# A change to a kernel

A Trainium2 kernel in raw Bass. Each change is traced through the code before it is run; then its result is given, and at the end why.

## The inputs

From the reference program:

~~~python
D_MODEL = 2048
BATCH = 1
SEQ = 256
DEPTH = 2
N_MIXERS = 2
N_S5 = (DEPTH + 1) // 2
N_DSA = DEPTH // 2
S5_GROUP = 16
S5_GROUPS = D_MODEL // S5_GROUP
S5_STATE = 64
DT_MIN = 0.001
DT_MAX = 0.1
N_HEADS = 16
HEAD_DIM = D_MODEL // N_HEADS
IDX_HEADS = 16
IDX_DIM = 64
TOPK_MAX = 256
Q_BLOCK = 128
ROPE_THETA = 10000.0
DSA_IN = 3 * D_MODEL + IDX_HEADS * IDX_DIM + IDX_HEADS + IDX_DIM
D_FF = ((8 * D_MODEL // 3 + 255) // 256) * 256
ALPHA = (2.0 * DEPTH) ** 0.25
BETA = (8.0 * DEPTH) ** -0.25
LN_EPS = 1e-5
kernel_name = "hybrid_s5_dsa_deepnorm_adaln"
_drawn_inputs = setup_inputs
def setup_inputs(seed: int = 0) -> dict:
    key = jax.random.key(seed)
    ks = jax.random.split(key, 24)
    f32 = jnp.float32
    D = D_MODEL
    def nrm(k, shape, scale):
        return jax.random.normal(k, shape, f32) * scale
    x = nrm(ks[0], (BATCH, SEQ, D), 1.0)
    c = nrm(ks[1], (BATCH, D), 1.0)
    positions = (jax.random.randint(ks[2], (BATCH, 1), 0, 4096) + jnp.arange(SEQ)[None, :]).astype(jnp.int32)
    ada_w = nrm(ks[3], (DEPTH, D, 6 * D), 0.1 * D ** -0.5)
    ada_b = nrm(ks[4], (DEPTH, 6 * D), 0.01)
    ln_g = 1.0 + nrm(ks[5], (DEPTH, 2, D), 0.02)
    ln_b = nrm(ks[6], (DEPTH, 2, D), 0.02)
    s5_in_w = nrm(ks[7], (N_S5, D, D), D ** -0.5)
    n_idx = jnp.arange(S5_STATE, dtype=f32)
    s5_a_re = -0.5 * jnp.exp(nrm(ks[8], (N_S5, S5_GROUPS, S5_STATE), 0.05))
    s5_a_im = math.pi * n_idx + nrm(ks[9], (N_S5, S5_GROUPS, S5_STATE), 0.05)
    s5_log_dt = jax.random.uniform(ks[10], (N_S5, S5_GROUPS), f32, math.log(DT_MIN), math.log(DT_MAX))
    s5_b_re = nrm(ks[11], (N_S5, S5_GROUPS, S5_STATE, S5_GROUP), (2 * S5_GROUP) ** -0.5)
    s5_b_im = nrm(ks[12], (N_S5, S5_GROUPS, S5_STATE, S5_GROUP), (2 * S5_GROUP) ** -0.5)
    s5_c_re = nrm(ks[13], (N_S5, S5_GROUPS, S5_GROUP, S5_STATE), S5_STATE ** -0.5)
    s5_c_im = nrm(ks[14], (N_S5, S5_GROUPS, S5_GROUP, S5_STATE), S5_STATE ** -0.5)
    s5_d = nrm(ks[15], (N_S5, D), 1.0)
    s5_glu_w = nrm(ks[16], (N_S5, D, 2 * D), D ** -0.5)
    s5_glu_w = s5_glu_w.at[:, :, :D].multiply(BETA)
    s5_glu_b = nrm(ks[17], (N_S5, 2 * D), 0.01)
    dsa_in_w = nrm(ks[18], (N_DSA, D, DSA_IN), D ** -0.5)
    dsa_out_w = nrm(ks[19], (N_DSA, D, D), BETA * D ** -0.5)
    ffn_w_in = nrm(ks[20], (DEPTH, D, 2 * D_FF), D ** -0.5)
    ffn_w_out = nrm(ks[21], (DEPTH, D_FF, D), BETA * D_FF ** -0.5)
    return {"x": x, "c": c, "positions": positions, "ada_w": ada_w, "ada_b": ada_b,
            "ln_g": ln_g, "ln_b": ln_b, "s5_in_w": s5_in_w, "s5_a_re": s5_a_re, "s5_a_im": s5_a_im,
            "s5_log_dt": s5_log_dt, "s5_b_re": s5_b_re, "s5_b_im": s5_b_im, "s5_c_re": s5_c_re,
            "s5_c_im": s5_c_im, "s5_d": s5_d, "s5_glu_w": s5_glu_w, "s5_glu_b": s5_glu_b,
            "dsa_in_w": dsa_in_w, "dsa_out_w": dsa_out_w, "ffn_w_in": ffn_w_in, "ffn_w_out": ffn_w_out}
def setup_inputs(seed=0):
    import zlib
    import numpy as np
    out = dict(_drawn_inputs(seed))
    spreads = {}
    factors = {'ada_b': 4.95,
     's5_a_re': 64.0,
     's5_a_im': 36.584,
     's5_log_dt': 37.856,
     's5_b_re': 48.496,
     's5_b_im': 51.208,
     's5_c_re': 49.584,
     's5_c_im': 49.576,
     's5_glu_b': 8.0}
    for name, (base, spread) in spreads.items():
        noise = np.random.default_rng([zlib.crc32(name.encode()), seed]).standard_normal(out[name].shape)
        drawn = base * np.exp(spread * noise) if base else spread * noise
        out[name] = __import__('jax').numpy.asarray(drawn.astype(out[name].dtype))
    for name, factor in factors.items():
        out[name] = (out[name] * factor).astype(out[name].dtype)
    return out
~~~

## The kernel

This version passes the check below. Parts that the changes do not touch are left out, as marked.

~~~python
from contextlib import ExitStack
import numpy as np
import concourse.bass as bass
from concourse import mybir
F32 = mybir.dt.float32
F32R = mybir.dt.float32r
I32 = mybir.dt.int32
ALU = mybir.AluOpType
ACT = mybir.ActivationFunctionType
AXX = mybir.AxisListType.X
ds = bass.ds
P = 128
SEQ = 256
TOK = SEQ // P
D = 2048
KT = D // P
DEPTH = 2
HEADS = 16
HD = D // HEADS
IDX_HEADS = 16
IDX_DIM = 64
TOPK = min(256, SEQ // 4)
D_FF = 5632
GROUPS = 128
GSIZE = 16
STATE = 64
ALPHA = (2.0 * DEPTH) ** 0.25
LN_EPS = 1e-5
# ... lines 29 to 34 stand in the diff
AW = 512
AU = D // P
VUNITS = HALVES * AU
FRONT = 2 * VUNITS
COLS = 5 * VUNITS
CRING = 8
MIXED = FRONT - AU
# ... lines 42 to 49 left out
CHUNKS = SEQ // 2
# ... lines 51 to 62 left out
def shape_constants():
    out = np.zeros((P, 98 + P), np.float32)
    for at, dim in ((0, HD), (HD // 2, IDX_DIM)):
# ... lines 66 to 72 left out
def build(nc, x, c, positions, ada_w, ada_b, ln_g, ln_b, s5_in_w, s5_a_re, s5_a_im, s5_log_dt, s5_b_re, s5_b_im,
          s5_c_re, s5_c_im, s5_d, s5_glu_w, s5_glu_b, dsa_in_w, dsa_out_w, ffn_w_in, ffn_w_out, consts, out):
    ctx = ExitStack()
    with ctx:
# ... lines 77 to 82 left out
        for name, size in (("xz", 16 * K), ("aT_hi", 16 * K), ("aT_lo", 16 * K), ("w_raw", 16 * K), ("w_hi", 16 * K),
                           ("w_lo", 16 * K), ("hT_hi", 16 * K), ("hT_lo", 16 * K), ("growA", 8 * K), ("growB", 8 * K),
# ... lines 85 to 89 left out
        ctx.enter_context(nc.sbuf_tensor("slab", [P, top[0] // 4], F32))
# ... lines 91 to 93 left out
        hT_hi = at("hT_hi", "hT_hi", [P, KT, SEQ], F32R)
        hT_lo = at("hT_lo", "hT_lo", [P, KT, SEQ], F32R)
        aT_hi = at("aT_hi", "aT_hi", [P, KT, SEQ], F32R)
        aT_lo = at("aT_lo", "aT_lo", [P, KT, SEQ], F32R)
        w_raw = at("w_raw", "w_raw", [P, RING, UK, NB])
        w_hi = at("w_hi", "w_hi", [P, RING, UK, NB], F32R)
        w_lo = at("w_lo", "w_lo", [P, RING, UK, NB], F32R)
        w_hi_more = at("w_hi_more", "uT", [P, RING, UK, NB], F32R)
        w_lo_more = at("w_lo_more", "ada_raw", [P, RING, UK, NB], F32R)
        last_row = at("last_row", "hT_hi", [P, 4, 2, NB])
# ... lines 104 to 129 left out
        soft = at("soft", "small", [P, 4, 4], plus=640)
# ... lines 131 to 183 left out
        qkT = at("qkT", "aT_hi", [P, 2 * HEADS, SEQ])
# ... lines 185 to 194 left out
        logit = at("logit", "stgA", [P, 4, SEQ])
        probT = at("probT", "stgB", [P, 2, SEQ])
        prob = [at("prob0", "stgB", [P, SEQ], plus=2 * K), at("prob1", "stgB", [P, SEQ], plus=3 * K),
                at("prob2", "phase", [P, SEQ], plus=2 * K), at("prob3", "sin", [P, SEQ])]
        PS = [ctx.enter_context(nc.psum_tensor("psA", [P, TOK, NB], F32)),
              ctx.enter_context(nc.psum_tensor("psB", [P, TOK, NB], F32))]
        T = ctx.enter_context(nc.psum_tensor("psT", [P, 2, NB], F32))
        M = ctx.enter_context(nc.psum_tensor("psM", [P, 2, NB], F32))
        keys = M[:, 0, SEQ:2 * SEQ].rearrange("p (t c) -> p t c", t=TOK)
        def sem(name):
            return ctx.enter_context(nc.semaphore(name))
        w_landed = [sem(f"w_landed{n}") for n in range(RING)]
        w_hi_ready, w_lo_ready, w_used = sem("w_hi_ready"), sem("w_lo_ready"), sem("w_used")
# ... lines 208 to 230 left out
        lg_read = sem("lg_read")
        lg_full, lg_ready, exp_done, p_ready, pT_full, pT_ready, o_full, o_hi, o_ready = (
            sem("lg_full"), sem("lg_ready"), sem("exp_done"), sem("p_ready"), sem("pT_full"), sem("pT_ready"),
            sem("o_full"), sem("o_hi"), sem("o_ready"))
# ... lines 235 to 249 left out
        for layer in range(DEPTH):
# ... lines 251 to 257 left out
            for part, n in enumerate(parts):
                ada = [[[(1, 4, 3)], [(0, 4, 8)], [(0, 3, 14)]], [[(1, 4, 24)], [], []]][layer][part]
                z_ada = [[[(0, 2, 6)], [(0, 2, 12)], []], [[(0, 1, 27)], [], []]][layer][part]
                runs += [Run("ff", n, ffn_w_in[layer], (done * NB, D_FF + done * NB), layer=layer, part=part, ada=ada,
                             before="ln" if part == 0 else None),
# ... lines 263 to 266 left out
        attn_out = next(r for r in runs if r.before == "attention")
        key_run = next(r for r in runs if r.kind == "ki")
        READ_AT, WEIGH_AT = 5, 7
        unit = turn = hs = aT_parts = norms = 0
        roped = 1
        use = [0, 0]
# ... lines 273 to 289 left out
        UNITS, TURNS, NORMS = unit, turn, norms
# ... lines 291 to 298 left out
        for r in runs:
            for i in range(r.n):
                for n in range(r.per):
# ... lines 302 to 305 left out
        def high(u):
            return w_hi[:, slots[u]] if slots[u] < RING else w_hi_more[:, slots[u] - RING]
        def low(u):
            return w_lo[:, slots[u]] if slots[u] < RING else w_lo_more[:, slots[u] - RING]
# ... lines 310 to 314 left out
        def filled_to(r):
            return r.unit + r.n * r.per if r is s5_in or splits_last(r) else UNITS
# ... lines 317 to 320 left out
        def not_gates(q):
            return sum(streamed(k)[3] is None for k in range(q))
        def ada_at(n, per):
            return [k for k in range(AU) if 1 + k * (per - 5) // AU == n]
        def ada_spread(r, i, n):
            c0, count, free = r.dense
            total = r.n * r.per - free
            return [divmod(e, AU) for e in range(count * AU) if e * total // (count * AU) == i * r.per + n]
        def ada_units(r, i, n):
# ... lines 330 to 332 left out
            return [(q, k) for k in ada_at(n, r.per)] if q is not None else []
        def ada_ended(r, i, n, later):
            if r.dense:
                at_ = i * r.per + n - later
                return [r.dense[0] + c for c, k in ada_spread(r, 0, at_) if k == AU - 1] if at_ >= 0 else []
            q = chunk_of(r, i)
            return [q] if q is not None and n == r.per - 5 + later else []
        def col_place(a):
            if a < FRONT:
                half, n = divmod(a, VUNITS)
                return n % 2, n // 2, half
            v, n = divmod(a, VUNITS)
            k, half = divmod(n, HALVES)
# ... lines 346 to 362 left out
        def heads_by(step):
            first = min(max(3 * (step - WEIGH_AT), 0), IDX_HEADS)
            second = min(max((5 * (step - WEIGH_AT - 11) + 1) // 2, 0), IDX_HEADS)
            return first + second
        def input_bank(n, g):
            if n > 4:
                q = 4 * (n - 4) + g
                return (PS[0], PS[1], T)[q // 2 % 3][:, q % 2]
            return (T, M)[g // 2][:, g % 2] if n % 2 else PS[g // 2][:, g % 2]
# ... lines 372 to 374 left out
            n = c - 1 + LEAD * half
            if n < LEAD:
                return 3 * n + 3
            if n < CHUNKS - 1:
                return 3 * LEAD + 6 * (n - LEAD) + 5 + half
            return 3 * LEAD + 6 * (CHUNKS - 1 - LEAD) + 3 * (n - CHUNKS + 2)
        def states_of(n, g):
# ... lines 382 to 392 stand in the diff
            if r is s5_in and i + s == 0:
                return r.unit + crossed.index((r.units - 1, 0)) + 1
            return r.unit + i * r.per + (s + 1) * r.units
        def cols(i, s):
            return slice(i * (2 * NB) + s * NB, i * (2 * NB) + s * NB + NB)
        block = ctx.enter_context(nc.Block())
        @block.sync
        def _(sp):
# ... lines 401 to 427 left out
            def w_unit(r, i, n):
                s, k = divmod(n, r.units)
                if r is s5_in and i == 0:
                    k, s = crossed[n]
                row = r.row + k * UK * P
                col = r.col[s] + i * r.step
                slot = (r.unit + i * r.per + n) % RING
                sp.dma_start(w_raw[:, slot, :, 0:r.width],
                             r.w[row:row + UK * P, col:col + r.width].rearrange("(k p) n -> p k n", p=P)
# ... lines 437 to 446 left out
            for n in range(8):
                if n < RING:
                    sp.wait_ge(col_used, MIXED - CRING + n + 1)
                else:
                    sp.wait_ge(w_lo_ready, n - RING + 1)
                w_unit(s5_in, 0, n)
                for a in range(MIXED + sum(beside[:max(0, n - 1)]), MIXED + sum(beside[:n])):
                    col_unit(a)
            for r in runs:
                if r is glu:
                    sp.wait_ge(w_lo_ready, glu.unit)
# ... lines 458 to 462 left out
                for i in range(r.n):
                    q = chunk_of(r, i)
                    for n in range(r.per):
                        u = r.unit + i * r.per + n
                        if r is glu and i == 0 and n < RING:
                            sp.wait_ge(col_used, glu_after(n))
                        elif r is glu and i == 0 and n == r.units - 1:
                            sp.wait_ge(w_lo_ready, u - RING + 2)
                        elif u >= 8 and not (r is glu and i == 0 and n == r.units):
                            sp.wait_ge(w_lo_ready, u - RING + 1)
                        if u >= 8:
                            w_unit(r, i, n)
                        if r.dense and i * r.per + n >= 2:
                            for q_, k in ada_units(r, 0, i * r.per + n - 2):
                                ada_unit(q_, k)
                        if q is not None:
                            first = r is glu and i == 0
                            if first and n == RING:
                                sp.wait_ge(y_full, len(PIECES))
                            if i == 1 and n == 0 and r.before == "ln":
                                sp.wait_ge(w_used, product(r, 0, 0))
# ... lines 484 to 495 left out
        def _(pool):
# ... lines 497 to 518 left out
            for r in runs:
# ... lines 520 to 532 left out
                if r.kind == "v":
# ... lines 534 to 536 left out
                    nc.gpsimd.affine_select(out=causal[:], in_=causal[:], compare_op=ALU.is_ge, fill=0.0, base=0,
                                            pattern=[[P, TOK], [-1, SEQ]], channel_multiplier=1).then_inc(constants, 1)
# ... lines 539 to 548 left out
            pool.wait_ge(w_used, runs[-1].unit)
# ... lines 550 to 555 left out
        def _(act):
            sent = [0]
            def hi_unit(u):
                act.wait_ge(w_landed[u % RING], (u // RING + 1) * 16)
                if tenants[u] >= 0:
                    act.wait_ge(w_used, tenants[u] + 1)
# ... lines 562 to 566 left out
                else:
                    nc.scalar.activation(high(u), w_raw[:, u % RING], ACT.Copy).then_inc(w_hi_ready, 1)
                sent[0] = u + 1
            def hi_to(place, most, end):
                for u in ready_at(sent[0], place, most, end):
                    hi_unit(u)
# ... lines 573 to 590 left out
            def read_row(half):
                act.wait_ge(col_used, (half + 1) * VUNITS)
                nc.scalar.activation(front_row[:, half], M[:, 0], ACT.Copy).then_inc(rows_read, 1)
# ... lines 594 to 603 left out
            def h_high(g):
                act.wait_ge(T_free, s5_in.hturn + g + 1)
                nc.scalar.activation(hT_hi[:, 4 * g:4 * g + 4], staged[g % 2][:], ACT.Copy).then_inc(h_hi, 1)
# ... lines 607 to 619 left out
            def half_h(r, t, g):
# ... lines 621 to 632 left out
                nc.scalar.activation(hT_hi[:, 4 * g:4 * g + 4, t * P:(t + 1) * P], h32, ACT.Copy).then_inc(h_hi, 1)
            def across(r):
                new = next_of(r)
                finish(r, r.n - 1, 0)
                end = r.unit + r.n * r.per
                hi_to(end - r.units, r.units, end)
# ... lines 639 to 642 left out
                u = new.unit
# ... lines 644 to 660 left out
                hi_to(u + new.units - 1, AHEAD, UNITS)
            def read_T(r, i, k, dst, hi=False):
                act.wait_ge(T_full, r.turn + i * r.turns + (k + 1))
                n = dst.shape[1] if len(dst.shape) > 2 else 1
                src = T[:].rearrange("p a (b t) -> p (a b) t", t=SEQ)
                src = src[:, 0:n] if len(dst.shape) > 2 else src[:, 0]
                ins = nc.scalar.activation(dst, src, ACT.Copy)
                ins.then_inc(T_hi if hi else T_free, 1)
# ... lines 669 to 672 left out
            def g_high(k):
                act.wait_ge(gelu_done, 2 + k // 4)
                nc.scalar.activation(hT_hi[:, 2 * k:2 * k + 2], uT[:, 2 * k:2 * k + 2], ACT.Copy).then_inc(g_hi, 1)
            def s5():
                act.wait_ge(w_used, glu.unit)
# ... lines 678 to 688 left out
                nc.scalar.activation(late_row[:, 0], M[:, 1], ACT.Copy).then_inc(rows_read, 1)
                for n in range(2):
                    hi_unit(glu.unit + n)
                act.wait_ge(col_used, glu_after(13))
                hi_unit(glu.unit + 2)
                act.wait_ge(col_used, 5 * VUNITS)
                nc.scalar.activation(late_row[:, 1], M[:, 0], ACT.Copy).then_inc(rows_read, 1)
# ... lines 696 to 699 left out
                hi_unit(glu.unit + 3)
# ... lines 701 to 703 left out
            def relu_heads(step):
                for n in range(heads_by(step), heads_by(step + 1)):
                    t, h = divmod(n, IDX_HEADS)
                    act.wait_ge(idx_full, n + 1)
                    if n >= 2:
                        act.wait_ge(idx_read, n - 1)
                    nc.scalar.activation(relu[:, n % 2, 0:(t + 1) * P], (T, M)[h // 2 % 2][:, h % 2, 0:(t + 1) * P],
# ... lines 711 to 724 stand in the diff
                        nc.scalar.activation(prob[a % 4][:, 0:N], logit[:, a % 4, 0:N], ACT.Exp, bias=soft[:, a % 4, 1:2],
# ... lines 726 to 732 stand in the diff
            def finish(r, i, s):
                if r.kind in ("u", "v") or (r.kind == "ff" and s == 0):
                    act.wait_ge(w_used, product(r, i, s))
                if r.kind == "u":
                    nc.scalar.activation(stg[s][:], PS[s][:], ACT.Copy).then_inc(ps_free[s], 1)
                if r.kind == "ff" and s == 0:
                    act.wait_ge(ps_free[1], r.use[1] + i)
                    nc.scalar.activation(stg[0][:], PS[0][:], ACT.Silu).then_inc(ps_free[0], 1)
# ... lines 741 to 743 left out
                if r.kind == "v":
                    nc.scalar.activation(v[:, :, cols(i, s)], PS[s][:], ACT.Copy).then_inc(ps_free[s], 1)
                if r.kind == "ki":
                    act.wait_ge(w_used, product(r, 0, 0))
                    nc.scalar.activation(kiT[0:r.width], M[0:r.width, 0, 0:SEQ], ACT.Copy).then_inc(key_raw, 1)
            def turned(r, i, s):
                if r.kind == "u":
                    read_T(r, i, s, uT[:, i * 8 + s * 4:i * 8 + s * 4 + 4])
                if r.kind == "rope":
                    read_T(r, i, s, qkT[:, i * 8 + s * 4:i * 8 + s * 4 + 4])
# ... lines 754 to 757 left out
                if r.kind == "ff" and s == 1:
                    read_T(r, i, 0, aT_hi[:, 4 * i:4 * i + 4], hi=True)
                if r.kind == "ki" and s == 0:
                    read_T(r, i, 0, kiT[:])
            for r in runs:
                if r.before == "s5":
                    s5()
                elif r.before == "attention":
                    attention()
                if r is s5_in:
                    act.wait_ge(dve_prep, 19)
                    hi_to(0, AHEAD, UNITS)
                    for n in range(r.per):
                        if n == 14:
                            finish(r, 0, 0)
                        hi_to(n, 2, UNITS)
# ... lines 774 to 778 left out
                for i in range(r is s5_in, r.n):
                    u = r.unit + i * r.per
                    last = closing(r, i)
                    for n in range(r.per):
                        if split(r, i, n // r.units):
                            continue
# ... lines 785 to 788 left out
                        hi_to(u + n, 2, filled_to(r))
# ... lines 790 to 793 left out
                        if r.kind == "v":
                            relu_heads(i * r.per + n)
# ... lines 796 to 803 left out
        def _(vec):
            V = nc.vector
            chain = [0]
            def link(ins):
                chain[0] += 1
                ins.then_inc(dve, 1)
                vec.wait_ge(dve, chain[0])
            sent = [0]
            def lo_unit(u):
                vec.wait_ge(w_hi_ready, u + 1)
                if key_run.unit <= u < key_run.unit + key_run.per:
                    part = (slice(None), slice(None), slice(0, key_run.width))
                    V.tensor_tensor(low(u)[part], w_raw[:, u % RING][part], high(u)[part].bitcast(F32), ALU.subtract
                                    ).then_inc(w_lo_ready, 1)
                else:
                    V.tensor_tensor(low(u), w_raw[:, u % RING], high(u).bitcast(F32), ALU.subtract).then_inc(w_lo_ready, 1)
                sent[0] = u + 1
            def lo_to(place, most, end):
                for u in ready_at(sent[0], place, most, end):
                    lo_unit(u)
# ... lines 824 to 993 left out
            def half_lo(r, t, g):
                vec.wait_ge(h_hi, r.h0 + 4 * t + g + 1)
                tok = slice(t * P, (t + 1) * P)
                V.tensor_tensor(hT_lo[:, 4 * g:4 * g + 4, tok], stg[g % 2][:, t].rearrange("p (b t) -> p b t", t=P),
                                hT_hi[:, 4 * g:4 * g + 4, tok].bitcast(F32), ALU.subtract).then_inc(h_ready, 1)
            def half_finish(r, norm, t):
                if t == 0:
                    vec.wait_ge(half_full, norm + 1)
                else:
                    vec.wait_ge(w_used, product(r, r.n - 1, 1))
# ... lines 1004 to 1115 left out
            def g_low(k):
                vec.wait_ge(g_hi, k + 1)
                V.tensor_tensor(hT_lo[:, 2 * k:2 * k + 2].rearrange("p a t -> p (a t)"), uT[:, 2 * k:2 * k + 2].rearrange("p a t -> p (a t)"),
                                hT_hi[:, 2 * k:2 * k + 2].rearrange("p a t -> p (a t)").bitcast(F32), ALU.subtract).then_inc(s5_done, 1)
            def s5():
# ... lines 1121 to 1148 left out
                lo_unit(glu.unit + 3)
                for k in range(4, 8):
                    g_low(k)
            def rope(r, i, s, heads, half, table):
                vec.wait_ge(w_used, product(r, i, s))
# ... lines 1154 to 1158 left out
                for t in range(TOK):
                    at0 = t * half + (0 if table == "h" else 2 * (HD // 2))
                    shape = [P, heads, 2, half]
                    cosb, sinb = (w[:, at0:at0 + half].unsqueeze(1).unsqueeze(1).to_broadcast(shape) for w in (cos_t, sin_t))
                    src = keys if r is key_run else PS[s]
# ... lines 1164 to 1181 left out
            def weigh(n):
                t, h = divmod(n, IDX_HEADS)
                N = (t + 1) * P
                vec.wait_ge(idx_relu, n + 1)
                if h == 0:
                    V.tensor_scalar(score[:, 0, 0:N], relu[:, n % 2, 0:N], wic[:, t, 0:1], None, ALU.mult).then_inc(idx_read, 1)
                else:
                    vec.wait_ge(idx_read, n)
                    V.scalar_tensor_tensor(out=score[:, 0, 0:N], in0=relu[:, n % 2, 0:N], scalar=wic[:, t, h:h + 1],
                                           in1=score[:, 0, 0:N], op0=ALU.mult, op1=ALU.add).then_inc(idx_read, 1)
            def hide_later(t):
                N = (t + 1) * P
                vec.wait_ge(idx_read, (t + 1) * IDX_HEADS)
                link(V.tensor_tensor(score[:, 1, 0:N], score[:, 0, 0:N], causal[:, t, 0:N], ALU.mult))
                link(V.tensor_tensor(score[:, 0, 0:N], score[:, 1, 0:N], off[:, t, 0:N], ALU.add))
            def take_best(t, first, end):
                N = (t + 1) * P
                for k in range(first, end):
                    a, b = k % 2, 1 - k % 2
                    link(V.max(best[:], score[:, a, 0:N]))
                    link(V.match_replace(score[:, b, 0:N], best[:], score[:, a, 0:N], TAKEN))
            def select(t):
                N = (t + 1) * P
                a = TOPK // 8 % 2
                link(V.tensor_scalar(score[:, 1 - a, 0:N], score[:, a, 0:N], (MASKED + TAKEN) / 2, None, ALU.is_le))
                link(V.tensor_tensor(score[:, a, 0:N], score[:, 1 - a, 0:N], causal[:, t, 0:N], ALU.mult))
                link(V.tensor_scalar(selb[:, t, 0:N], score[:, a, 0:N], -1.0, UNSEEN, ALU.add, ALU.mult))
# ... lines 1209 to 1224 left out
                if late == 0:
                    hide_later(1)
                if 1 <= late <= 6:
                    take_best(1, (4 * late - 2) // 3, (4 * late + 2) // 3)
                if late == 7:
                    select(1)
            def attention():
# ... lines 1232 to 1259 stand in the diff
                        V.reciprocal(soft[:, b % 4, 3:4], soft[:, b % 4, 2:3]).then_inc(dve, 1)
                        chain[0] += 1
# ... lines 1262 to 1272 stand in the diff
                o_lo(A // 4 - 1)
            def finish(r, i, s):
                full = r.use[s] + i + 1
                if r.kind == "z":
                    vec.wait_ge(w_used, product(r, i, s))
                    c = cols(i, s)
                    gate = 0 if r is attn_out else D
                    g = grow[:, gate + i * (2 * NB) + s * NB:gate + i * (2 * NB) + s * NB + NB].unsqueeze(1).to_broadcast([P, TOK, NB])
                    V.tensor_tensor(stg[s][:], PS[s][:], g, ALU.mult).then_inc(ps_free[s], 1)
# ... lines 1282 to 1287 left out
                if r.kind == "glu":
                    vec.wait_ge(w_used, product(r, i, s))
                    if s == 0:
                        vec.wait_ge(glub_landed, i * 32 + 32)
                    V.tensor_tensor(stg[s][:], PS[s][:], glub[:, s].unsqueeze(1).to_broadcast([P, TOK, NB]), ALU.add
# ... lines 1293 to 1301 left out
                if r.kind == "ff" and s == 1:
                    vec.wait_ge(ps_free[0], r.use[0] + i + 1)
                    vec.wait_ge(w_used, product(r, i, 1))
                    V.tensor_tensor(stg[1][:], stg[0][:], PS[1][:], ALU.mult).then_inc(ps_free[1], 1)
# ... lines 1306 to 1314 left out
            for r in runs:
                if r.before == "s5":
                    s5()
                elif r.before == "attention":
                    attention()
                if r is s5_in:
# ... lines 1321 to 1323 left out
                    lo_to(0, AHEAD, UNITS)
                    for n in range(r.per):
                        lo_to(n, 2, UNITS)
# ... lines 1327 to 1333 left out
                for i in range(r is s5_in, r.n):
                    u = r.unit + i * r.per
                    last = closing(r, i)
                    for n in range(r.per):
                        if split(r, i, n // r.units):
                            continue
# ... lines 1340 to 1343 left out
                        lo_to(u + n, 2, filled_to(r))
                        if r.before == "ln" and i == 0 and n in (9, 11, 13, 15):
                            affine(r.norm, (n - 9) // 2, ALPHA)
                        if r is glu and i == 0 and n == 4:
                            add_columns(2, M[:, 1])
                            add_columns(3, M[:, 0])
                        for c, kk in ada_units(r, i, n):
                            ada_unit(c, kk)
# ... lines 1352 to 1365 left out
        def _(pe):
            MM = nc.tensor.matmul
# ... lines 1368 to 1486 left out
            def crossing():
                pe.wait_ge(act_prep, 29)
                for n in range(s5_in.per):
# ... lines 1490 to 1499 left out
                    pe.wait_ge(w_lo_ready, n + 1)
                    hi, lo = operands(s5_in, 0, s, k)
                    for t in range(TOK):
                        ins = products(s5_in, s, k, t, n, hi, lo)
                    ins.then_inc(w_used, 1)
            def inputs(n):
# ... lines 1506 to 1512 left out
                for f2 in range(2):
                    f = 2 * n + f2
                    for ri in range(2):
                        for d in range(2):
                            for g in range(4):
                                rows, c0 = slice(32 * g, 32 * g + 32), (2 * f2 + ri) * CHUNKS
                                ins = MM(input_bank(n, g)[:, c0 + d:c0 + CHUNKS], Btab[d][ri][rows, f, :],
                                         uT[rows, f, d:SEQ - d:2], start=f2 + ri + d == 0,
                                         stop=f2 + ri + d == 3, tile_position=(32 * g, 0))
                ins.then_inc(bu_full, 1)
            def outputs(n, between, pairs):
                half, c0 = PIECES[n]
                def place(f, d):
# ... lines 1526 to 1529 left out
                    return PS[f // 4][:, f // 2 % 2, at0:at0 + HALF]
                per = 4 if half else 2
                for f in range(8 * half, 8 * half + 8):
                    MM(place(f, 1), K0[:, f], uT[:, f, 2 * c0 + 1:2 * (c0 + HALF):2], start=n != 2 and f % per == 0, stop=False)
                pe.wait_ge(rec, rec_after(half, c0 + HALF - 1))
                for f in range(8 * half, 8 * half + 8):
                    for d in range(2):
                        for ri in range(2):
                            for g in range(4):
                                rows = slice(32 * g, 32 * g + 32)
                                ins = MM(place(f, d)[rows], Ctab[d][ri][:, f, rows], st[:, c0:c0 + HALF, half, g, ri, f % 8],
                                         start=False, stop=n > 0 and f % per == per - 1 and d + ri == 2)
# ... lines 1542 to 1545 left out
            def s5():
# ... lines 1547 to 1560 left out
                for j in range(4):
                    if j == 2:
                        pe.wait_ge(gate_done, 2)
                    MM(T[:, j % 2], ident[:, 32 * j:32 * j + 1].to_broadcast([P, P]), gate_row[:], start=True, stop=True
# ... lines 1565 to 1569 left out
            def scores(step):
                for n in range(heads_by(step + 1), heads_by(step + 2)):
                    t, h = divmod(n, IDX_HEADS)
                    N = (t + 1) * P
                    if n == 0:
                        pe.wait_ge(T_free, attn_out.turn)
# ... lines 1576 to 1579 left out
                    MM((T, M)[h // 2 % 2][:, h % 2, 0:N], qiT[rows, h // 2, t * P:(t + 1) * P], kiT[rows, 0:N],
                       start=True, stop=True).then_inc(idx_full, 1)
            def key_products(k, u, hi, lo):
                for kk in range(UK):
                    kt = k * UK + kk
                    for m, (a_, b_) in enumerate(((hi, high(u)), (hi, low(u)), (lo, high(u)))):
                        ins = MM(M[0:key_run.width, 0, 0:SEQ], b_[:, kk, 0:key_run.width], a_[:, kt], start=kt == 0 and m == 0,
                                 stop=kt == KT - 1 and m == 2)
# ... lines 1588 to 1591 left out
                    ins = nc.tensor.transpose(keys[:, t, 0:key_run.width], kiT[0:key_run.width, t * P:(t + 1) * P],
                                              ident[0:key_run.width, 0:key_run.width])
                ins.then_inc(key_turned, 1)
            def attention():
                pe.wait_ge(ps_free[0], attn_out.use[0])
                pe.wait_ge(ps_free[1], attn_out.use[1])
                A = TOK * HEADS
# ... lines 1599 to 1610 stand in the diff
                    if 3 <= a < A + 3:
                        b = a - 3
# ... lines 1613 to 1632 stand in the diff
                    turn_T(r.turn + i * r.turns + (s + 1), [ready], lambda t, j: stg[s][:, t, j * P:(j + 1) * P])
                if r.kind == "ff" and s == 1:
                    turn_T(r.turn + i + 1, [(ps_free[1], r.use[1] + i + 1)], lambda t, j: stg[1][:, t, j * P:(j + 1) * P])
                if r.kind == "ki":
                    pe.wait_ge(rope_ready, r.roped + 1)
                    pe.wait_ge(T_free, r.turn)
                    for t in range(TOK):
                        ins = nc.tensor.transpose(T[:, 0, t * P:(t + 1) * P], stg[0][:, t, 0:P], ident[:])
                    ins.then_inc(T_full, 1)
            def operands(r, i, s, k, t=None):
                if r.kind == "z" and r.before is None:
                    pe.wait_ge(T_free, ff_turn + k // 2 + 1)
                    return aT_hi, aT_lo
# ... lines 1646 to 1652 stand in the diff
                    pe.wait_ge(h_ready, r.h0 + 4 * (TOK - 1 if t is None else t) + k // 2 + 1)
                return hT_hi, hT_lo
            def products(r, s, k, t, u, hi, lo):
                tok = slice(t * P, (t + 1) * P)
                for kk in range(UK):
                    kt = k * UK + kk
                    for m, (a_, b_) in enumerate(((hi, high(u)), (hi, low(u)), (lo, high(u)))):
                        ins = MM(PS[s][:, t, 0:r.width], a_[:, kt, tok], b_[:, kk, 0:r.width], start=kt == 0 and m == 0,
                                 stop=k == r.units - 1 and kk == UK - 1 and m == 2)
                return ins
            def across(r):
# ... lines 1664 to 1666 left out
                for t in range(TOK):
                    for k in range(r.units):
                        if t == 0:
                            pe.wait_ge(w_lo_ready, u + k + 1)
                        elif new and k >= 4:
                            half_turn(new, 0, k - 4)
                        ins = products(r, 1, k, t, u + k, *operands(r, i, 1, k))
                        if t == 1:
                            ins.then_inc(w_used, 1)
# ... lines 1676 to 1680 left out
                for t in range(TOK):
                    for k in range(new.units):
# ... lines 1683 to 1688 left out
                        if t == 0:
                            pe.wait_ge(w_lo_ready, new.unit + k + 1)
                        ins = products(new, 0, k, t, new.unit + k, *operands(new, 0, 0, k, t))
                        if t == 1:
                            ins.then_inc(w_used, 1)
            for r in runs:
                if r is s5_in:
                    crossing()
                elif r.before == "s5":
                    s5()
                elif r.before == "attention":
                    attention()
                for i in range(r is s5_in, r.n):
                    u = r.unit + i * r.per
                    last = closing(r, i)
                    for n in range(r.per):
                        s, k = divmod(n, r.units)
                        if split(r, i, s):
                            continue
                        if last and n == (READ_AT if last[0] is key_run else 3):
                            turn(*last, last[0].blocks - 1)
                        if n == 1 and last and last[0] is key_run:
                            turn_keys()
                        if r is s5_in and n == 1:
                            turn(r, 0, 0)
                        if s == 1 and k == 3:
                            turn(r, i, 0)
# ... lines 1716 to 1721 stand in the diff
                        hi, lo = operands(r, i, s, k)
                        if r is key_run:
                            ins = key_products(k, u + n, hi, lo)
                        else:
                            for t in range(TOK):
                                ins = products(r, s, k, t, u + n, hi, lo)
                        ins.then_inc(w_used, 1)
# ... lines 1729 to 1732 left out
                        if r.kind == "v":
                            scores(i * r.per + n)
# ... lines 1735 to 1742 left out
def kernel(**inputs):
# ... lines 1744 to 1753 left out
    args.append(nc.dram_tensor("out", (1, SEQ, D), F32, kind="ExternalOutput").ap())
# ... lines 1755 to 1757 left out
~~~

## The check

Each version is built for the chip and then run in the instruction-level simulator with its race detector on. The run must end, and the outputs must be finite and agree with the reference within bounds. A version can fail by a data race, a semaphore race, a deadlock, NaN or inf, wrong values, a read of memory that it has not written, or a refusal by the build. The simulator fills memory that was never written with NaN and refuses most reads of bytes that still belong to an earlier tile. The race detector takes semaphore waits and drains, with what follows from them, as order. Queue order serves between TensorE's matmuls and transposes, except in the row-tile case below; on another engine it does not order a compute instruction's write after an earlier compute instruction's read, whatever the distance. It also counts as data races, when nothing orders them, two engines on one PSUM bank and 32-partition quadrant, reads included; two matmuls from different row tiles of one tiling mode into one bank and quadrant; and two Pool instructions in which different Q7 cores both read or both write the same 16 partitions, the cores being counted from each operand's start partition. A wait on an engine's compute instruction covers its earlier compute instructions. Most reads of SBUF or PSUM bytes last written under another tensor's name are refused, padding included.

## Change 1, to the kernel above

~~~diff
--- before.py
+++ after.py
@@ -29,6 +29,10 @@
 ROPE_THETA = 10000.0
 NB = 512
 UK = 2
+EARLY = 4
+EARLY_AT = (12, 20)
+FLOW = 3
+LATE_LO = 4
 RING = 4
 CW = 1024
 HALVES = D // CW
@@ -382,11 +386,24 @@
             bank = input_bank(n, g).rearrange("p (f r c) -> p c r f", f=2, r=2)
             half, f = divmod(2 * n, 8)
             return st[:, :, half, g, :, f:f + 2], bank
+        def step_of(a):
+            g, rest = divmod(a, 4 * TOK)
+            t, h = divmod(rest, 4)
+            return t, 4 * g + h
+        def keys_of(a):
+            return (step_of(a)[0] + 1) * P
         def closing(r, i):
             if i:
                 return r, i - 1
             before = runs.index(r) - 1
             return None if r.before or before < 0 else (runs[before], runs[before].n - 1)
+        def logit_bank(a):
+            return PS[1][:, a % 2]
+        def early_products(a):
+            per = 6 * UK
+            first, second = (min(max(FLOW * (a - s), 0), EARLY // 2 * per) for s in EARLY_AT)
+            before = [min(max(FLOW * (a - 1 - s), 0), EARLY // 2 * per) for s in EARLY_AT]
+            return sum(before), first + second
         def closes(r):
             return r is runs[-1] or bool(runs[runs.index(r) + 1].before)
         def product(r, i, s):
@@ -711,14 +728,15 @@
                                          ACT.Relu, scale=IDX_DIM ** -0.5).then_inc(idx_relu, 1)
             def attention():
                 A = TOK * HEADS
+                hi_to(attn_out.unit, 1, UNITS)
                 for a in range(A + 3):
                     if 2 <= a < A + 2:
                         b = a - 2
-                        N = (b // HEADS + 1) * P
+                        N = keys_of(b)
                         act.wait_ge(pT_full, b + 1)
                         nc.scalar.activation(probT[:, b % 2, 0:N], T[:, b % 2, 0:N], ACT.Copy).then_inc(pT_ready, 1)
                     if a < A:
-                        N = (a // HEADS + 1) * P
+                        N = keys_of(a)
                         act.wait_ge(lg_ready, a + 1)
                         if a >= 4:
                             act.wait_ge(pT_full, a - 3)
@@ -726,7 +744,7 @@
                                              accum_out=soft[:, a % 4, 2:3]).then_inc(exp_done, 1)
                     if a >= 6 and a % 4 == 2:
                         g = (a - 6) // 4
-                        t, h = divmod(4 * g, HEADS)
+                        t, h = step_of(4 * g)
                         act.wait_ge(o_full, g + 1)
                         nc.scalar.activation(hT_hi[:, h:h + 4, t * P:(t + 1) * P],
                                              M[:, g % 2].rearrange("p (h t) -> p h t", t=P), ACT.Copy).then_inc(o_hi, 1)
@@ -1232,28 +1250,23 @@
                 vec.wait_ge(T_full, attn_out.turn)
                 A = TOK * HEADS
                 def o_lo(g):
-                    t, h = divmod(4 * g, HEADS)
+                    t, h = step_of(4 * g)
                     vec.wait_ge(o_hi, g + 1)
                     V.tensor_tensor(hT_lo[:, h:h + 4, t * P:(t + 1) * P], M[:, g % 2].rearrange("p (h t) -> p h t", t=P),
                                     hT_hi[:, h:h + 4, t * P:(t + 1) * P].bitcast(F32), ALU.subtract).then_inc(o_ready, 1)
                 for a in range(A + 2):
+                    if a == LATE_LO:
+                        lo_to(attn_out.unit, 1, UNITS)
                     if a >= 9 and a % 4 == 1:
                         o_lo((a - 9) // 4)
                     if a < A:
-                        t = a // HEADS
-                        N = (t + 1) * P
+                        t, h = step_of(a)
+                        N = keys_of(a)
                         vec.wait_ge(lg_full, a + 1)
                         if a >= 4:
                             vec.wait_ge(exp_done, a - 3)
-                        V.scalar_tensor_tensor(out=logit[:, a % 4, 0:N], in0=PS[a % 2][:, a // 2 % 2, 0:N], scalar=HD ** -0.5,
+                        V.scalar_tensor_tensor(out=logit[:, a % 4, 0:N], in0=logit_bank(a)[:, 0:N], scalar=HD ** -0.5,
                                                in1=selb[:, t, 0:N], op0=ALU.mult, op1=ALU.add).then_inc(lg_read, 1)
-                    if 1 <= a <= A:
-                        b = a - 1
-                        N = (b // HEADS + 1) * P
-                        vec.wait_ge(lg_read, b + 1)
-                        V.reduce_max(soft[:, b % 4, 0:1], logit[:, b % 4, 0:N], AXX).then_inc(dve, 1)
-                        chain[0] += 1
-                        largest = chain[0]
                     if a >= 2:
                         b = a - 2
                         vec.wait_ge(exp_done, b + 1)
@@ -1262,11 +1275,11 @@
                         inverse = chain[0]
                     if 1 <= a <= A:
                         b = a - 1
-                        vec.wait_ge(dve, largest)
-                        V.tensor_scalar(soft[:, b % 4, 1:2], soft[:, b % 4, 0:1], -1.0, None, ALU.mult).then_inc(lg_ready, 1)
+                        vec.wait_ge(lg_read, b + 1)
+                        V.reduce_max(soft[:, b % 4, 1:2], logit[:, b % 4, 0:keys_of(b)], AXX, negate=True).then_inc(lg_ready, 1)
                     if a >= 2:
                         b = a - 2
-                        N = (b // HEADS + 1) * P
+                        N = keys_of(b)
                         vec.wait_ge(dve, inverse)
                         V.tensor_scalar(prob[b % 4][:, 0:N], prob[b % 4][:, 0:N], soft[:, b % 4, 3:4], None, ALU.mult
                                         ).then_inc(p_ready, 1)
@@ -1599,12 +1612,37 @@
                 pe.wait_ge(idx_relu, TOK * IDX_HEADS)
                 pe.wait_ge(chunk_stored, attn_out_chunks)
                 def logits(a):
-                    t, h = divmod(a, HEADS)
-                    N = (t + 1) * P
-                    if a >= 4:
-                        pe.wait_ge(lg_read, a - 3)
-                    MM(PS[a % 2][:, a // 2 % 2, 0:N], qkT[:, h, t * P:(t + 1) * P], qkT[:, HEADS + h, 0:N],
+                    t, h = step_of(a)
+                    N = keys_of(a)
+                    if a >= 2:
+                        pe.wait_ge(lg_read, a - 1)
+                    MM(logit_bank(a)[:, 0:N], qkT[:, h, t * P:(t + 1) * P], qkT[:, HEADS + h, 0:N],
                        start=True, stop=True).then_inc(lg_full, 1)
+                def values(b):
+                    t, h = step_of(b)
+                    pe.wait_ge(pT_ready, b + 1)
+                    if b % 4 == 0 and b >= 8:
+                        pe.wait_ge(o_ready, b // 4 - 1)
+                    for k in range(t + 1):
+                        ins = MM(M[:, b // 4 % 2, b % 4 * P:(b % 4 + 1) * P], v[:, k, h * P:(h + 1) * P],
+                                 probT[:, b % 2, k * P:(k + 1) * P], start=k == 0, stop=k == t)
+                    if b % 4 == 3:
+                        ins.then_inc(o_full, 1)
+                def beside_attention(a):
+                    for e in range(*early_products(a)):
+                        k, rest = divmod(e, 6 * UK)
+                        t, rest = divmod(rest, 3 * UK)
+                        kk, m = divmod(rest, 3)
+                        kt, u = k * UK + kk, attn_out.unit + k
+                        if e % (6 * UK) == 0:
+                            pe.wait_ge(w_lo_ready, u + 1)
+                            hi, lo = operands(attn_out, 0, 0, k)
+                        else:
+                            hi, lo = hT_hi, hT_lo
+                        a_, b_ = ((hi, high(u)), (hi, low(u)), (lo, high(u)))[m]
+                        ins = MM(PS[0][:, t], a_[:, kt, t * P:(t + 1) * P], b_[:, kk], start=kt == 0 and m == 0, stop=False)
+                        if e % (6 * UK) == 6 * UK - 1:
+                            ins.then_inc(w_used, 1)
                 for a in range(A + 4):
                     if a < A:
                         logits(a)
@@ -1613,20 +1651,12 @@
                         pe.wait_ge(p_ready, b + 1)
                         if b >= 2:
                             pe.wait_ge(pT_ready, b - 1)
-                        for k in range(b // HEADS + 1):
+                        for k in range(step_of(b)[0] + 1):
                             ins = nc.tensor.transpose(T[:, b % 2, k * P:(k + 1) * P], prob[b % 4][:, k * P:(k + 1) * P], ident[:])
                         ins.then_inc(pT_full, 1)
                     if a >= 4:
-                        b = a - 4
-                        t, h = divmod(b, HEADS)
-                        pe.wait_ge(pT_ready, b + 1)
-                        if b % 4 == 0 and b >= 8:
-                            pe.wait_ge(o_ready, b // 4 - 1)
-                        for k in range(t + 1):
-                            ins = MM(M[:, b // 4 % 2, b % 4 * P:(b % 4 + 1) * P], v[:, k, h * P:(h + 1) * P],
-                                     probT[:, b % 2, k * P:(k + 1) * P], start=k == 0, stop=k == t)
-                        if b % 4 == 3:
-                            ins.then_inc(o_full, 1)
+                        values(a - 4)
+                    beside_attention(a)
             def turn(r, i, s):
                 if r.kind in ("u", "rope", "idx"):
                     ready = (ps_free[s], r.use[s] + i + 1) if r.kind == "u" else (rope_ready, r.roped + i * 2 + (s + 1))
@@ -1646,7 +1676,7 @@
                 if r.kind == "glu":
                     pe.wait_ge(s5_done, min(8, k + 1 + 8 * s + 8 * i))
                 elif r.before == "attention":
-                    pe.wait_ge(o_ready, (TOK - 1) * HEADS // 4 + k // 2 + 1)
+                    pe.wait_ge(o_ready, TOK * (k // 2 + 1))
                 elif r.before == "x":
                     pe.wait_ge(h_ready, r.h0 + k // 2 + 1)
                 elif r.before == "ln":
@@ -1716,6 +1746,8 @@
                         if r is glu and i == 0 and n == 3:
                             turn_row(2, M[:, 1], late_row[:, 0])
                             turn_row(3, M[:, 0], late_row[:, 1])
+                        if r is attn_out and i == 0 and n < EARLY:
+                            continue
                         if k == 0 and r.use[s] + i:
                             pe.wait_ge(ps_free[s], r.use[s] + i)
                         pe.wait_ge(w_lo_ready, u + (n + 1))
~~~

### Trace

1. Hunks in the diff's order.
 - Constants EARLY=4, EARLY_AT=(12,20), FLOW=3, LATE_LO=4.
 - `step_of` and `keys_of` reorder the 32 attention steps. `logit_bank` gives PS[1][:, a % 2]. `early_products` gives the range of early matmuls.
 - ACT: `hi_to(attn_out.unit, 1, UNITS)` before the loop, with N and (t, h) from the helpers.
 - DVE: `lo_to` at a = 4, logits read from PS[1], and a negated reduce_max straight into soft[...,1:2]; the `dve` increment and `largest` go.
 - PE: logits wait on lg_read ≥ a-1, `values` is factored out, and `beside_attention` writes PS[0] and increments w_used.
 - `operands`: the o_ready threshold becomes `TOK * (k // 2 + 1)`.
 - Main PE loop: units n < 4 of attn_out, i = 0, are skipped.

2. Step order. `divmod(a, 8)`, then `divmod(rest, 4)`: a=0..3 is t=0, heads 0-3; a=4..7 is t=1, heads 0-3; a=8 is t=0, head 4; a=31 is t=1, head 15. Each (t, h) occurs once. Groups of four share t and have consecutive heads, so `step_of(4 * g)` with `h:h + 4` matches M's four slices in both `o_lo` and the ACT copy. N is 128 or 256, from the same a on every engine, so logit, prob, T and probT are read only as far as that step wrote them.
 t=1 is now needed at a=4 instead of 16. Is selb[:, 1] ready? `select(1)` appears in the code for `late == 7`, and the attention loop, shown whole, contains no part of it. The old loop already consumed selb there, so the selection precedes it on DVE, with each instruction closed by `link`.

3. Logit banks. logits(2) rewrites PS[1] bank 0 after lg_read ≥ 1, meaning logits(0) was read. logits(17) waits for 16, covering step 15 in bank 1. logits(31) waits for 30. While DVE reads bank a%2, PE may write only the other. Does that starve DVE? DVE at trip a needs lg_full a+1. PE at trip a needs lg_read a-1, given in DVE trip a-2. There is no cycle.

4. Negated maximum. DVE trip a waits `lg_read, b + 1`, then reduce_max reads logit[b%4] and increments lg_ready; ACT waits lg_ready before Exp with bias soft[...,1:2]. Could the write to column 1 overtake Exp of step b-4? In trip a=b+1 DVE has waited exp_done ≥ a-3 = b-2, which covers steps up to b-3. Trip 32 has earlier waits that cover more. logit[a%4] is rewritten after exp_done ≥ a-3; Exp a-4 had waited on its reduce_max, so that read is also over. Column 0 has no reader left among the printed lines.
 The removed `dve` increment left together with its `chain[0] += 1`, so `inverse` still equals the count after the reciprocal. The Trainium skill does not say what `negate` does; read as the negated result it equals the removed multiply by -1.

5. Early range. per = 12 and each half is capped at 24. a=12 gives nothing. a=13 gives e 0..2, a=16 gives 9..11, a=20 gives 21..23, a=21 gives 24..26, a=28 gives 45..47; later trips are empty. In all 48 = 4 units × (2 t × 2 kk × 3 m). For unit 0, e=0 starts PS[0][:,0] and e=6 starts PS[0][:,1]; each is a full 2 KiB bank of its own. The PSUM page says the first matmul clears its whole bank's bits, and neither bank holds another open group. The main loop resumes at k=4 with kt=8, no start, and stops at k=7. Products per t are complete and not duplicated.

6. Is PS[0] free then? `pe.wait_ge(ps_free[0], attn_out.use[0])` stands at the head of attention; that replaces the skipped `k == 0` wait. No other engine touches PS[0] in the loop now, since the logits moved to PS[1]. At n=8, s=1 products write PS[1]: PE has by then waited p_ready 32 through DVE, after all lg_read increments.

7. o_ready and a possible cycle. e=0 at PE a=13 waits o_ready ≥ 2. o_lo(1) stands at the top of DVE a=13; it needs o_hi 2 from ACT a=10, which needs o_full 2 from values(7) at PE a=11. DVE a=12 needs lg_full 13, issued at PE a=12, and exp_done 11 from ACT a=10. Nothing needs PE past a=12. e=24 at a=21 waits o_ready ≥ 4: o_lo(3) at DVE a=21, o_hi 4 from ACT a=18, values(15) at PE a=19. ACT a=18 needs pT_full 17, given at PE a=19. This closes too.
 Contents: k=0,1 read kt 0..3, heads 0-3 for both t, groups 0 and 1; k=2,3 read groups 2 and 3; k=6,7 wait for 8. o_lo follows o_hi, so one semaphore covers both hT_hi and hT_lo. Later groups write other heads.

8. Weights. PE needs w_lo_ready up to attn_out.unit+4 by e=36, at a=25. If DVE were to make one of those only after attention, the kernel would hang. `ready_at` and AHEAD are left out; the new `hi_to` and `lo_to` move the place to attn_out.unit with at most one unit. With four slots, unit +3 takes the place of unit -1, whose w_used is already due before attention; its raw load waits w_lo_ready for unit -1, also earlier. A reach to unit +4 in four slots would make ACT wait on w_used from e=11, and that would be circular, but no printed line shows such a reach. DVE's lo at a=4 waits on a high part issued before ACT's loop, so that wait alone closes no cycle.

9. w_used counts. Four increments move from the main loop into attention, in the same unit order, and `continue` removes exactly four. `product(...)` thresholds for attn_out need units up to 7, after attention. Early w_used might release something in the left-out SP or Pool lines; ACT and DVE slot reuse comes after their own attention loops. No turn is skipped by `continue`: `closing(attn_out, 0)` is None, and `turn(r, i, 0)` belongs to s=1.

10. M and probT. values group G waits o_ready ≥ G-1, so bank G%2 was read for group G-2. probT slot b%2 is rewritten after pT_full b+1, and values(b-2) precedes that transpose on PE. Early matmuls sit after `values` and touch only PS[0], hT and the weight slots. All are full-array matmuls, so no row tiles meet.

11. Weighing. No certain fault was found. The riskiest new access is the early read of hT and weight slots during attention; `pe.wait_ge(w_lo_ready, u + 1)` and the o_ready threshold close its data side. What remains is a hang if the unseen lookahead does not reach unit +3 or reaches too far. The forecast is a pass.

Verdict before the run: it passes the check (chance of passing: 82 in 100).

### Result

The version passed the check.

## Why change 1 passed

A near version failed with a data race:

~~~text
PsumBankConflict: PSUM bank conflict (core 0): DVE READ(psB) and the earlier PE WRITE(psB) both use PSUM bank 2, partitions 0-31, and nothing orders them: the earlier instruction is PE instruction #7419 and engine DVE is only synchronized with PE instructions through #7418.
Prior Instruction I-20862 :  PE Matmult out=[dt.float32@psB_set+256:[[1024, 128], [1, 128]]] in=[dt.float32@qkT_153_set+4352:[[8192, 128], [1, 128]], dt.float32@qkT_153_set+256:[[8192, 128], [1, 128]]] start_tensor_calc=True stop_tensor_calc=True tile_size=(128, 128) tile_position=(0, 0)  update:S[lg_full]++1
[cut]
~~~

From that version to this one:

~~~diff
--- before.py
+++ after.py
@@ -399,5 +399,5 @@
             return None if r.before or before < 0 else (runs[before], runs[before].n - 1)
         def logit_bank(a):
-            return PS[1][:, a // 2 % 2, a % 2 * SEQ:(a % 2 + 1) * SEQ]
+            return PS[1][:, a % 2]
         def early_products(a):
             per = 6 * UK
@@ -1615,6 +1615,6 @@
                     t, h = step_of(a)
                     N = keys_of(a)
-                    if a >= 4:
-                        pe.wait_ge(lg_read, a - 3)
+                    if a >= 2:
+                        pe.wait_ge(lg_read, a - 1)
                     MM(logit_bank(a)[:, 0:N], qkT[:, h, t * P:(t + 1) * P], qkT[:, HEADS + h, 0:N],
                        start=True, stop=True).then_inc(lg_full, 1)
~~~

The riskiest point is the move of the logits out of four banks. Before the change, `PS[a % 2][:, a // 2 % 2, 0:N]` gave four consecutive steps four different banks, so `lg_read` at `a - 3` sufficed. PS[0] is now kept for the early products, which leaves the two banks of PS[1].

`PS[1][:, a % 2]` puts neighbouring steps in different banks. `pe.wait_ge(lg_read, a - 1)` holds the write of step a until step a-2, the last user of that bank, has been read.

The near version packed steps a and a+1 into halves of one bank and waited only for `a - 3`. Its message names a PE write at `psB_set+256` with qkT offsets 4352 and 256. That is `logits(1)`: head 1, t = 0, second half of the bank. No wait stands between it and `logits(0)`. DVE was synchronized only through PE #7418, likely `logits(0)`, and was reading psB, likely step 0; its instruction is not printed.

The deciding rule is in the PSUM skill page and the check: a TensorE write and a VectorE read in one bank and quadrant collide even on disjoint columns, so order must be by bank. `lg_full` orders step a's write before its read, but not step a+1's write.

The trace in hindsight. The forecast was right. Step 3 decided it: only bank a%2 is written while the other is read, with waits of 16 at a=17 and 30 at a=31, which recount correctly. So do the early ranges (48 products, a=13 to 28) and the o_ready waits of 2 and 4. 

Step 8 rested on the left-out `ready_at`, `AHEAD`, `slots` and `tenants`. Its four slots hold for `w_raw`, while `high` and `low` can also reach `w_hi_more` and `w_lo_more`. Step 9 could not see the left-out SP and Pool waits. Step 4 guessed at `negate`. The pass settles all three for this run in the simulator, not for the chip.

To carry over. When a change packs or moves PSUM tiles that one engine fills while another reads, check that every write is ordered after the last read of its whole bank, not just of its own columns. When the number of banks falls, recount the wait's distance.
